# A change to a kernel

A Trainium2 kernel in raw Bass for eight cores. Each change is traced through the code before it is run; then its result is given, and at the end why.

## The inputs

From the reference program:

~~~python
D_MODEL = 2048
BATCH = 8
SEQ = 2048
DEPTH = 1
GM_WIDTH = 2048
CHUNK = 128
GM_GROUPS = 16
GM_GROUP_DIM = GM_WIDTH // GM_GROUPS
MLA_HEADS = 16
Q_LORA = 512
KV_LORA = 256
QK_NOPE = 128
QK_ROPE = 64
V_HEAD = 128
ROPE_THETA = 10000.0
Q_BLOCK = 128
D_FF = 5632
CONV_W = 3
EPS = 1e-6
N_MOD = 6
IN_SIZES = (GM_WIDTH, GM_WIDTH, Q_LORA, KV_LORA, QK_ROPE, D_MODEL, D_MODEL)
IN_COLS = sum(IN_SIZES)
IN_SPLITS = tuple(int(s) for s in np.cumsum(IN_SIZES)[:-1])
kernel_name = "hybrid_gmlp_mla_convffn_block"
def setup_inputs(seed: int = 0) -> dict:
    key = jax.random.key(seed)
    ks = jax.random.split(key, 32)
    f32 = jnp.float32
    nrm = lambda k, shape, s: jax.random.normal(k, shape, f32) * s
    gain = lambda k, n: 1.0 + 0.02 * jax.random.normal(k, (n,), f32)
    offset = jax.random.randint(ks[2], (BATCH, 1), 0, 4096, dtype=jnp.int32)
    positions = (jnp.arange(SEQ, dtype=jnp.int32)[None, :] + offset).astype(jnp.int32)
    return {
        "x": nrm(ks[0], (BATCH, SEQ, D_MODEL), 1.0),
        "c": nrm(ks[1], (BATCH, D_MODEL), 1.0),
        "positions": positions,
        "w_ada": nrm(ks[3], (D_MODEL, N_MOD * D_MODEL), 0.5 * D_MODEL ** -0.5),
        "b_ada": nrm(ks[4], (N_MOD * D_MODEL,), 0.01),
        "pre_norm1_g": gain(ks[5], D_MODEL),
        "w_in": nrm(ks[6], (D_MODEL, IN_COLS), D_MODEL ** -0.5),
        "gm_ln_g": gain(ks[7], GM_WIDTH),
        "gm_ln_b": nrm(ks[8], (GM_WIDTH,), 0.01),
        "gm_w_s": nrm(ks[9], (GM_GROUPS, CHUNK, CHUNK), CHUNK ** -0.5),
        "gm_b_s": 1.0 + 0.02 * jax.random.normal(ks[10], (GM_GROUPS, CHUNK), f32),
        "w_branch_a": nrm(ks[11], (GM_WIDTH, D_MODEL), GM_WIDTH ** -0.5),
        "q_norm_g": gain(ks[12], Q_LORA),
        "w_uq": nrm(ks[13], (Q_LORA, MLA_HEADS * (QK_NOPE + QK_ROPE)), Q_LORA ** -0.5),
        "kv_norm_g": gain(ks[14], KV_LORA),
        "w_ukv": nrm(ks[15], (KV_LORA, MLA_HEADS * (QK_NOPE + V_HEAD)), KV_LORA ** -0.5),
        "w_branch_b": nrm(ks[16], (MLA_HEADS * V_HEAD, D_MODEL), (MLA_HEADS * V_HEAD) ** -0.5),
        "w_out": nrm(ks[17], (D_MODEL, D_MODEL), D_MODEL ** -0.5),
        "post_norm1_g": gain(ks[18], D_MODEL),
        "pre_norm2_g": gain(ks[19], D_MODEL),
        "w_up": nrm(ks[20], (D_MODEL, 2 * D_FF), D_MODEL ** -0.5),
        "conv_w": nrm(ks[21], (CONV_W, 2 * D_FF), CONV_W ** -0.5),
        "conv_b": nrm(ks[22], (2 * D_FF,), 0.01),
        "w_down": nrm(ks[23], (D_FF, D_MODEL), D_FF ** -0.5),
        "post_norm2_g": gain(ks[24], D_MODEL),
    }
~~~

## The kernel

This version passes the check below. Parts that the changes do not touch are left out, as marked.

~~~python
import numpy as np
import concourse.bass as bass
import concourse.mybir as mybir
from concourse.bass_utils import run_bass_kernel_spmd
F32 = mybir.dt.float32
BF16 = mybir.dt.bfloat16
I32 = mybir.dt.int32
AF = mybir.ActivationFunctionType
ALU = mybir.AluOpType
AX = mybir.AxisListType
SIZE = {F32: 4, I32: 4, BF16: 2}
D = 2048
S = 2048
KC = D // 128
NB = 2
NT = S // NB
NTT = NT // 128
EPS = 1e-6
D_FF = 5632
FC = D_FF // 128
C_BADA, C_G1, C_G2, C_GP1, C_GP2, C_LNG, C_LNB, C_QG, C_KVG, C_C, C_CW, C_CB = (
    0, 96, 112, 128, 144, 160, 176, 192, 196, 198, 214, 478)
C_INV, C_SGN, C_NPI, C_NPS = 566, 567, 568, 569
NCOL = 570
class Mem:
    def __init__(self, n):
        self.ws = np.full(n, -1, np.int64)
        self.wv = np.zeros(n, np.int64)
        self.rd = {}
class Prog:
    ENG = ("pe", "act", "dve", "pool", "sp")
    def __init__(self, nc):
        self.nc = nc
        self.ops = {e: [] for e in self.ENG}
        self.sems = {e: nc.alloc_semaphore("s_" + e) for e in self.ENG}
        self.cnt = {e: 0 for e in self.ENG}
        self.waited = {e: {} for e in self.ENG}
        self.semobj = {self.sems[e].num: self.sems[e] for e in self.ENG}
        self.mem = {}
        self.idx = {}
        self.dcnt = {}
        self.dsems = {}
    def dsem(self, name):
        if name not in self.dsems:
            s = self.nc.alloc_semaphore("d_" + name)
            self.dsems[name] = s
            self.semobj[s.num] = s
            self.dcnt[s.num] = 0
        return self.dsems[name].num
# ... lines 50 to 76 left out
        lo = (int(a.offset) % ap[0][0] + offs) * es
# ... lines 78 to 81 left out
    def _deps(self, eng, reads, writes):
        need = {}
        def add(sems, vals):
            for s in np.unique(sems):
                if s >= 0:
                    v = int(vals[sems == s].max())
                    need[int(s)] = max(need.get(int(s), 0), v)
# ... lines 89 to 105 left out
        for s, v in need.items():
            if w.get(s, 0) < v:
                waits.append((s, v))
                w[s] = v
        return waits
    def _mark(self, sem, val, reads, writes):
        for a in reads:
            m, i, _ = self.where(a)
            if sem not in m.rd:
                m.rd[sem] = np.zeros(len(m.ws), np.int64)
            m.rd[sem][i] = np.maximum(m.rd[sem][i], val)
        for a in writes:
            m, i, _ = self.where(a)
            m.ws[i] = sem
            m.wv[i] = val
            for vals in m.rd.values():
                vals[i] = 0
    def op(self, eng, fn, reads=(), writes=()):
        waits = self._deps(eng, reads, writes)
        self.cnt[eng] += 1
        sem = self.sems[eng].num
        self.ops[eng].append((waits, fn, (sem, 1)))
        self._mark(sem, self.cnt[eng], reads, writes)
    def dma(self, eng, name, fn, reads=(), writes=()):
        sem = self.dsem(name)
        waits = self._deps(eng, reads, writes)
        w = self.waited[eng]
        if w.get(sem, 0) < self.dcnt[sem]:
            waits.append((sem, self.dcnt[sem]))
            w[sem] = self.dcnt[sem]
        self.dcnt[sem] += 16
        self.ops[eng].append((waits, fn, (sem, 16)))
        self._mark(sem, self.dcnt[sem], reads, writes)
    def wait_stores(self, eng, names):
        waits = [(self.dsem(n), self.dcnt[self.dsem(n)]) for n in names]
        self.ops[eng].append((waits, None, None))
    def emit(self):
        nc, ops, semobj = self.nc, self.ops, self.semobj
        def run(e, lst):
            for waits, fn, inc in lst:
                for s, v in waits:
                    e.wait_ge(semobj[s], v)
                if fn is None:
                    continue
                ins = fn(e)
                if inc is not None:
                    ins.then_inc(semobj[inc[0]], inc[1])
        with nc.Block() as block:
            @block.tensor
            def _(e):
                run(e, ops["pe"])
            @block.scalar
            def _(e):
                run(e, ops["act"])
            @block.vector
            def _(e):
                run(e, ops["dve"])
            @block.gpsimd
            def _(e):
                run(e, ops["pool"])
            @block.sync
            def _(e):
                run(e, ops["sp"])
class WPool:
    def __init__(self, P, nc, nslots, elems):
        self.P = P
        self.slots = [nc.alloc_sbuf_tensor("wslot%d" % i, [128, elems], BF16) for i in range(nslots)]
        self.plan = []
        self.issued = 0
        self.cur = 0
        self.live = 1
    def declare(self, tag, src, kc, ncols):
        self.plan.append((tag, src, kc, ncols))
    def _issue(self, i):
        tag, src, kc, ncols = self.plan[i]
        s = i % len(self.slots)
        dst = self.slots[s][:, 0:kc * ncols].rearrange("p (k o) -> p k o", k=kc)
        self.P.dma("pool", "w%d" % s, lambda e, dst=dst, src=src: e.dma_start(out=dst, in_=src), writes=[dst])
    def next(self, tag):
        i = self.cur
        assert self.plan[i][0] == tag, (self.plan[i][0], tag)
        while self.issued < min(len(self.plan), i + 1 + len(self.slots) - self.live):
            self._issue(self.issued)
            self.issued += 1
        self.cur += 1
        _, _, kc, ncols = self.plan[i]
        s = i % len(self.slots)
        return self.slots[s][:, 0:kc * ncols].rearrange("p (k o) -> p k o", k=kc)
O_U, O_V, O_QL, O_KVL, O_KPE, O_GA, O_GB = 0, 2048, 4096, 4608, 4864, 4928, 6976
SCALE = float(192 ** -0.5)
PI = float(np.pi)
def build():
    nc = bass.Bass("TRN2", target_bir_lowering=False)
    P = Prog(nc)
    dt = lambda name, shape, ty, kind: nc.dram_tensor(name, shape, ty, kind=kind).ap()
    x_d = dt("x", [S, D], F32, "ExternalInput")
    pos_d = dt("pos", [1, S], I32, "ExternalInput")
    cols_d = dt("cols", [128, NCOL], F32, "ExternalInput")
    w_ada_d = dt("w_ada", [D, 6 * D], F32, "ExternalInput")
    w_in_d = dt("w_in", [D, 9024], F32, "ExternalInput")
    wsT_d = dt("wsT", [128, 16, 128], F32, "ExternalInput")
    bs_d = dt("bs", [1, 2048], F32, "ExternalInput")
    w_ag_d = dt("w_ag", [D, 2 * D], F32, "ExternalInput")
    w_bg_d = dt("w_bg", [D, 2 * D], F32, "ExternalInput")
    w_lat_d = dt("w_lat", [D, 1024], F32, "ExternalInput")
    w_pair_d = dt("w_pair", [8, 128, 3072], F32, "ExternalInput")
    w_out_d = dt("w_out", [D, D], F32, "ExternalInput")
    w_up2_d = dt("w_up2", [D, 2 * D_FF], F32, "ExternalInput")
    w_down_d = dt("w_down", [D_FF, D], F32, "ExternalInput")
    out_d = dt("out", [S, D], F32, "ExternalOutput")
    gg_d = nc.dram_tensor("gg_scr", [2, D], F32).ap()
    sb = lambda name, shape, ty: nc.alloc_sbuf_tensor("sb_" + name, shape, ty)
    cols = sb("cols", [128, NCOL], F32)
    modc = sb("modc", [128, 96], F32)
    prm = sb("prm", [128, 4, KC], F32)
    scb = sb("scb", [128, KC], BF16)
    ident = sb("ident", [128, 128], BF16)
    ones = sb("ones", [128, 128], BF16)
    maskneg = sb("maskneg", [128, 128], BF16)
    stat = sb("stat", [128, 256], F32)
    epsc = sb("epsc", [128, 1], F32)
    halo = sb("halo", [128, 2 * FC, 2], F32)
    big = sb("big", [128, 32768], BF16)
    mrg = sb("mrg", [128, KC, NT], BF16)
    scr = sb("scr", [128, 12288], BF16)
    xtr = sb("xtr", [128, 10240], BF16)
    kvgT = sb("kvgT", [128, 2, S], BF16)
    kpe_dup = sb("kpe_dup", [128, S], BF16)
    ps = [nc.alloc_psum_tensor("ps%d" % i, [128, 512], F32) for i in range(8)]
    wp = WPool(P, nc, 3, KC * 512)
    hT = big[:, 0:16384].rearrange("p (k t) -> p k t", k=KC)
    A3 = big[:, 16384:32768].rearrange("p (n c) -> p n c", n=8)
    A4 = big[:, 16384:32768].rearrange("p (n g q) -> p n g q", n=8, g=16)
    oT = big[:, 16384:32768].rearrange("p (h t) -> p h t", h=16)
    xs = [scr[:, 0:4096].bitcast(F32), scr[:, 4096:8192].bitcast(F32)]
    xn = [scr[:, 8192:10240], scr[:, 10240:12288]]
    WmT = scr[:, 0:2048].rearrange("p (g q) -> p g q", g=16)
    bsb = scr[:, 2048:6144].bitcast(F32).rearrange("p (g q) -> p g q", g=16)
    Cg = scr[:, 6144:10240].bitcast(F32).rearrange("p (g q) -> p g q", g=16)
    tmpb = [scr[:, 10240:10752], scr[:, 11264:11776]]
    tmpf = [scr[:, 10240:11264].bitcast(F32), scr[:, 11264:12288].bitcast(F32)]
    junkv = scr[:, 10240:12288]
    sqb = [scr[:, 0:512], scr[:, 512:1024]]
    posi = scr[:, 2048:4096].bitcast(I32)
    angf = scr[:, 4096:6144].bitcast(F32)
    targ = scr[:, 6144:8192].bitcast(F32)
    QnT = [scr[:, 0:1024], scr[:, 1024:2048]]
    Qr = [scr[:, 2048:3072], scr[:, 3072:4096]]
    ptile = [scr[:, 8192 + 512 * k:8192 + 512 * (k + 1)] for k in range(4)]
    rec = scr[:, 10240:11264].bitcast(F32)
    rt1 = scr[:, 11264:12288].bitcast(F32)
    qgT = xtr[:, 0:4096].rearrange("p (c t) -> p c t", c=4)
    cos2 = xtr[:, 4096:5120]
    sin_s = xtr[:, 5120:6144]
    KV = ((scr[:, 4096:6144], scr[:, 6144:8192].rearrange("p (k d) -> p k d", k=16)),
          (xtr[:, 6144:8192], xtr[:, 8192:10240].rearrange("p (k d) -> p k d", k=16)))
    gg1b = xtr[:, 0:4096].bitcast(F32)
    y1 = big[:, :].bitcast(F32).rearrange("p (n o) -> p n o", n=8)
    hb = [scr[:, 2080 * i:2080 * i + 2052].bitcast(F32) for i in range(2)]
    yb = [scr[:, 4160 + 1024 * i:5184 + 1024 * i].bitcast(F32) for i in range(2)]
    sgb = scr[:, 6208:6720]
    y2a = mrg[:, :, :].rearrange("p k t -> p (k t)").bitcast(F32).rearrange("p (q n o) -> p q n o", q=2, n=8)
    y2b = scr[:, 0:8192].bitcast(F32).rearrange("p (n o) -> p n o", n=8)
    y2c = big[:, 16384:24576].bitcast(F32).rearrange("p (n o) -> p n o", n=8)
    x1t = [big[:, 24576 + 4096 * i:28672 + 4096 * i].bitcast(F32) for i in range(2)]
    gg2c = [scr[:, 8192:9216].bitcast(F32), scr[:, 9216:10240].bitcast(F32)]
    def gT(f):
        if f < 32:
            return big[:, f * NT:(f + 1) * NT]
        if f < 42:
            return xtr[:, (f - 32) * NT:(f - 31) * NT]
        return scr[:, 10240 + (f - 42) * NT:10240 + (f - 41) * NT]
    rot = {"n": 0, "lo": 4, "cnt": 4}
    def gbank():
        b = rot["lo"] + rot["n"] % rot["cnt"]
        rot["n"] += 1
        return ps[b][:, :]
    prot = {"n": 0}
    def pbank():
        b = 1 + prot["n"] % 7
        prot["n"] += 1
        return ps[b][:, :]
    def mm(out, pairs, reads):
        def go(e):
            for k, (a, b) in enumerate(pairs):
                ins = e.matmul(out, lhsT=a, rhs=b, start=(k == 0), stop=(k == len(pairs) - 1))
            return ins
        P.op("pe", go, reads=reads, writes=[out])
    def act(out, in_, func, reads=(), writes=(), **kw):
        extra = [kw[k] for k in ("scale", "bias") if k in kw and not isinstance(kw[k], float)]
        acc = [kw["accum_out"]] if "accum_out" in kw else []
        P.op("act", lambda e: e.activation(out=out, in_=in_, func=func, **kw),
             reads=[in_] + extra + list(reads), writes=[out] + acc + list(writes))
    def tt(out, in0, in1, op, eng="dve"):
        P.op(eng, lambda e: e.tensor_tensor(out=out, in0=in0, in1=in1, op=op), reads=[in0, in1], writes=[out])
    def ts(out, in0, s1, s2, op0, op1=None, eng="dve"):
        extra = [s for s in (s1, s2) if s is not None and not isinstance(s, float)]
        kw = {} if op1 is None else {"op1": op1}
        P.op(eng, lambda e: e.tensor_scalar(out=out, in0=in0, scalar1=s1, scalar2=s2, op0=op0, **kw),
             reads=[in0] + extra, writes=[out])
    def stt(out, in0, s, in1, op0, op1):
        extra = [] if isinstance(s, float) else [s]
        P.op("dve", lambda e: e.scalar_tensor_tensor(out=out, in0=in0, scalar=s, in1=in1, op0=op0, op1=op1),
             reads=[in0, in1] + extra, writes=[out])
    def copy(out, in_, eng="dve"):
        P.op(eng, lambda e: e.tensor_copy(out=out, in_=in_), reads=[in_], writes=[out])
    def recip(out, in_):
        P.op("dve", lambda e: e.reciprocal(out=out, in_=in_), reads=[in_], writes=[out])
    def wsrc(w_d, c0, ncols):
        return w_d[:, c0:c0 + ncols].rearrange("(k p) o -> p k o", p=128)
    def consts(plan):
        if plan:
            return
        P.op("pool", lambda e: e.memset(epsc[:, :], EPS), writes=[epsc[:, :]])
        P.op("pool", lambda e: e.memset(ones[:, :], 1.0), writes=[ones[:, :]])
        P.dma("sp", "cols", lambda e: e.dma_start(out=cols[:, :], in_=cols_d), writes=[cols[:, :]])
        f = xtr[:, 0:256].bitcast(F32)
        P.op("pool", lambda e: e.memset(f, 1.0), writes=[f])
        P.op("pool", lambda e: e.affine_select(out=f, in_=f, pattern=[[-1, 128]], compare_op=ALU.is_equal, fill=0.0,
                                               base=0, channel_multiplier=1), reads=[f], writes=[f])
        copy(ident[:, :], f, "pool")
        m = xtr[:, 256:512].bitcast(F32)
        P.op("pool", lambda e: e.memset(m, 0.0), writes=[m])
        P.op("pool", lambda e: e.affine_select(out=m, in_=m, pattern=[[1, 128]], compare_op=ALU.is_ge, fill=-30000.0,
                                               base=0, channel_multiplier=-1), reads=[m], writes=[m])
        copy(maskneg[:, :], m, "pool")
        P.op("pool", lambda e: e.memset(halo[:, :, :], 0.0), writes=[halo[:, :, :]])
        act(scb[:, :], cols[:, C_C:C_C + KC], AF.Silu)
    def ada(plan, j):
        if plan:
            wp.declare(("ada", j), wsrc(w_ada_d, j * 512, 512), KC, 512)
            return
        wv = wp.next(("ada", j))
        out = gbank()
        def go(e):
            for oc in range(4):
                for kc in range(KC):
                    ins = e.matmul(out[:, oc:oc + 1], lhsT=wv[:, kc, oc * 128:(oc + 1) * 128], rhs=scb[:, kc:kc + 1],
                                   start=(kc == 0), stop=(kc == KC - 1))
            return ins
        P.op("pe", go, reads=[wv, scb[:, :]], writes=[out])
        tt(modc[:, 4 * j:4 * j + 4], out[:, 0:4], cols[:, C_BADA + 4 * j:C_BADA + 4 * j + 4], ALU.add)
    def mod_in(sl):
        c = 16 + 48 * sl
        stt(prm[:, 2 * sl, :], modc[:, c:c + KC], 1.0, cols[:, C_G1 + 16 * sl:C_G1 + 16 * sl + KC], ALU.add, ALU.mult)
    def mod_gate(sl):
        c = 32 + 48 * sl
        out = prm[:, 2 * sl + 1, :]
        tt(out, modc[:, c:c + KC], cols[:, C_GP1 + 16 * sl:C_GP1 + 16 * sl + KC], ALU.mult)
        P.dma("sp", "gg", lambda e: e.dma_start(out=gg_d[sl:sl + 1, :].rearrange("o (k p) -> p (o k)", p=128), in_=out,
                                                 allow_slow_non_contiguous=True),
              reads=[out], writes=[("gg", sl)])
    def gscale(sl, kc):
        return prm[:, 2 * sl, kc:kc + 1]
    def gshift(sl, kc):
        return modc[:, 48 * sl + kc:48 * sl + kc + 1]
    def rstd(out, sq, n):
        act(out, sq, AF.Sqrt, scale=1.0 / n, bias=epsc[:, 0:1])
        recip(out, out)
    def turn(src, b, sl, dst, n):
        for half in range(2):
            pv = ps[2 * b + half][:, :].bitcast(BF16)
            def tr(e, half=half, pv=pv):
                for k in range(8):
                    kc = half * 8 + k
                    ins = e.transpose(out=pv[:, k * 128:(k + 1) * 128], in_=src[:, kc * 128:(kc + 1) * 128], identity=ident[:, :])
                return ins
            P.op("pe", tr, reads=[src, ident[:, :]], writes=[pv])
            for k in range(8):
# ... lines 375 to 378 left out
                else:
                    ts(o, i, gscale(sl, kc), gshift(sl, kc), ALU.mult, ALU.add)
    def load_x(n, r0, src_d, keys=()):
        b = n % 2
        P.dma("sp", "xs%d" % b, lambda e: e.dma_start(out=xs[b], in_=src_d[r0:r0 + 128, :]), reads=list(keys), writes=[xs[b]])
# ... lines 384 to 386 left out
        def stage_a(i):
            b = i % 2
            load_x(i, blk * NT + i * 128, x_d)
            sq, rs = stat[:, 2 * b:2 * b + 1], stat[:, 2 * b + 1:2 * b + 2]
            act(xn[b], xs[b], AF.Square, accum_out=sq)
            rstd(rs, sq, D)
            ts(xn[b], xs[b], rs, None, ALU.mult)
# ... lines 394 to 398 left out
    def gmlp_setup(plan):
# ... lines 400 to 406 left out
        for q4 in range(4):
            out = ps[q4][:, :]
            def go(e, q4=q4, out=out):
                for k in range(4):
                    ins = e.matmul(out[:, k * 128:(k + 1) * 128], lhsT=ones[:, :], rhs=WmT[:, q4 * 4 + k, :], start=True, stop=True)
                return ins
# ... lines 413 to 416 left out
    def vphase(plan, blk):
        for j in range(4):
            if plan:
                wp.declare(("v", blk, j), wsrc(w_in_d, O_V + j * 512, 512), KC, 512)
                continue
            wv = wp.next(("v", blk, j))
            for n in range(8):
                out = gbank()
                h = hT[:, :, n * 128:(n + 1) * 128]
                mm(out, [(h[:, kc, :], wv[:, kc, :]) for kc in range(KC)], [wv, h])
                act(A3[:, n, j * 512:(j + 1) * 512], out, AF.Gelu_apprx_tanh)
    def mixing(plan):
        if plan:
            return
        def c6(n):
            c = 32 + 6 * (n % 3)
            return [stat[:, c + k:c + k + 1] for k in range(6)]
        def a_act(n):
            s1, s2 = c6(n)[:2]
            act(junkv, A3[:, n, :], AF.Identity, accum_out=s1)
            act(junkv, A3[:, n, :], AF.Square, accum_out=s2)
        def a_dve1(n):
            s1, s2, mu, var, rsd, nb = c6(n)
            ts(mu, s1, 1.0 / 2048, None, ALU.mult)
            tt(var, mu, mu, ALU.mult)
            stt(var, s2, 1.0 / 2048, var, ALU.mult, ALU.subtract)
        def a_sqrt(n):
            s1, s2, mu, var, rsd, nb = c6(n)
            act(rsd, var, AF.Sqrt, scale=1.0, bias=epsc[:, 0:1])
        def a_dve2(n):
            s1, s2, mu, var, rsd, nb = c6(n)
            recip(rsd, rsd)
            stt(nb, mu, -1.0, rsd, ALU.mult, ALU.mult)
        def b_norm_mm(n):
            s1, s2, mu, var, rsd, nb = c6(n)
            ts(A3[:, n, :], A3[:, n, :], rsd, nb, ALU.mult, ALU.add)
            for q4 in range(4):
                out = ps[4 * (n % 2) + q4][:, :]
                def go(e, q4=q4, out=out):
                    for k in range(4):
                        g = q4 * 4 + k
                        ins = e.matmul(out[:, k * 128:(k + 1) * 128], lhsT=A3[:, n, g * 128:(g + 1) * 128],
                                       rhs=WmT[:, g, :], start=True, stop=True)
                    return ins
                P.op("pe", go, reads=[A3[:, n, q4 * 512:(q4 + 1) * 512], WmT], writes=[out])
        def b_ev(n):
            for q4 in range(4):
                copy(A4[:, n, 4 * q4:4 * q4 + 4, :].rearrange("p g q -> p (g q)"), ps[4 * (n % 2) + q4][:, :])
# ... lines 465 to 493 left out
    def branch(plan, blk, which):
        w_d = w_ag_d if which == "a" else w_bg_d
        for j in range(8):
            if plan:
                wp.declare((which, blk, j), wsrc(w_d, j * 512, 512), KC, 512)
            else:
                wv = wp.next((which, blk, j))
                for oc in range(2):
                    o = j * 2 + oc
                    for t in range(2):
                        pg, py = gbank(), gbank()
                        tf = tmpf[t]
                        h = hT[:, :, t * 512:(t + 1) * 512]
                        mm(pg, [(wv[:, kc, 256 + oc * 128:256 + (oc + 1) * 128], h[:, kc, :]) for kc in range(KC)], [wv, h])
                        act(tf, pg, AF.Sigmoid)
                        src = [A4[:, 4 * t:4 * t + 4, g, :] if which == "a" else oT[:, g, t * 512:(t + 1) * 512] for g in range(16)]
                        mm(py, [(wv[:, g, oc * 128:(oc + 1) * 128], src[g]) for g in range(16)], [wv] + src)
                        mo = mrg[:, o, t * 512:(t + 1) * 512]
                        if which == "a":
                            tt(mo, py, tf, ALU.mult)
                        else:
                            tt(tf, py, tf, ALU.mult)
                            tt(mo, mo, tf, ALU.add)
            if blk == 0 and j % 2 == 1:
                ada(plan, (12 if which == "a" else 20) + j // 2)
    def rope_tables(T0):
        P.dma("sp", "posi", lambda e: e.dma_start(out=posi, in_=pos_d[:, T0:T0 + NT].partition_broadcast(128)), writes=[posi])
        copy(angf, posi)
        ts(angf, angf, cols[:, C_INV:C_INV + 1], None, ALU.mult)
        HI = 6.28125
        LO = float(2 * np.pi - 6.28125)
        ts(targ, angf, float(1 / (2 * np.pi)), None, ALU.mult)
        copy(posi, targ)
        copy(targ, posi)
        stt(angf, targ, -HI, angf, ALU.mult, ALU.add)
        stt(angf, targ, -LO, angf, ALU.mult, ALU.add)
        ts(angf, angf, -PI, PI, ALU.max, ALU.min)
        act(sin_s, angf, AF.Sin, scale=cols[:, C_SGN:C_SGN + 1])
        ts(targ, angf, PI / 2, 2 * PI, ALU.is_gt, ALU.mult)
        stt(targ, angf, PI / 2, targ, ALU.add, ALU.subtract)
        ts(targ, targ, -PI, PI, ALU.max, ALU.min)
        act(cos2, targ, AF.Sin)
    def latents(plan, blk):
        T0 = blk * NT
        wblk = []
        wp.live = 2
        for j in range(2):
            if plan:
                wp.declare(("lat", blk, j), wsrc(w_lat_d, j * 512, 512), KC, 512)
            else:
                wblk.append(wp.next(("lat", blk, j)))
        wp.live = 1
        if plan:
            return
        wq, wk = wblk
        for t in range(2):
            h = hT[:, :, t * 512:(t + 1) * 512]
            tsl = slice(t * 512, (t + 1) * 512)
            asl = slice(T0 + t * 512, T0 + (t + 1) * 512)
            def norm(nch, w, gcol, dst, bank, tf, n):
                def total(c):
                    P.op("pe", lambda e: e.matmul(bank, lhsT=ones[:, :], rhs=sqb[c % 2], start=(c == 0), stop=(c == nch - 1)),
                         reads=[ones[:, :], sqb[c % 2]], writes=[bank])
                for c in range(nch):
                    out = gbank()
                    mm(out, [(w[:, kc, c * 128:(c + 1) * 128], h[:, kc, :]) for kc in range(KC)], [w, h])
                    act(sqb[c % 2], out, AF.Square)
                    act(dst(c), out, AF.Copy, scale=cols[:, gcol + c:gcol + c + 1])
                    if c >= 1:
                        total(c - 1)
                total(nch - 1)
                act(tf, bank, AF.Sqrt, scale=1.0 / n, bias=epsc[:, 0:1])
                recip(tf, tf)
                for c in range(nch):
                    tt(dst(c), dst(c), tf, ALU.mult)
            norm(4, wq, C_QG, lambda c: qgT[:, c, tsl], ps[2][:, :], tmpf[0], 512)
            norm(2, wk, C_KVG, lambda c: kvgT[:, c, asl], ps[3][:, :], tmpf[1], 256)
            if t == 0:
                rope_tables(T0)
            pr_, psw = gbank(), gbank()
            for out, c0 in ((pr_, 256), (psw, 384)):
                mm(out, [(wk[:, kc, c0:c0 + 128], h[:, kc, :]) for kc in range(KC)], [wk, h])
            tt(tmpf[0], pr_, cos2[:, tsl], ALU.mult)
            tt(tmpf[1], psw, sin_s[:, tsl], ALU.mult)
            tt(kpe_dup[:, asl], tmpf[0], tmpf[1], ALU.add)
    def attention(plan, blk):
        T0 = blk * NT
        nk512 = (T0 + NT) // 512
        for pr in range(8):
            if plan:
                wp.declare(("pair", blk, pr), w_pair_d[pr].rearrange("p (k o) -> p k o", k=1), 1, 3072)
                if blk == 0 and pr % 2 == 1:
                    ada(True, 16 + pr // 2)
                continue
            rot["lo"], rot["cnt"] = 5, 3
            if pr == 0:
                P.op("pool", lambda e: e.memset(Qr[0][64:128, :], 0.0), writes=[Qr[0]])
                P.op("pool", lambda e: e.memset(Qr[1][0:64, :], 0.0), writes=[Qr[1]])
            w = wp.next(("pair", blk, pr))[:, 0, :]
            qn = w[:, 0:1024].rearrange("p (k o) -> p k o", k=4)
            qr = w[:, 1024:1536].rearrange("p (k o) -> p k o", k=4)
            qs = w[:, 1536:2048].rearrange("p (k o) -> p k o", k=4)
            kn = w[:, 2048:2560].rearrange("p (k o) -> p k o", k=2)
            vv = w[:, 2560:3072].rearrange("p (k o) -> p k o", k=2)
            for t in range(2):
                tsl = slice(t * 512, (t + 1) * 512)
                q = qgT[:, :, tsl]
                for hd in range(2):
                    out = pbank()
                    mm(out, [(qn[:, c, hd * 128:(hd + 1) * 128], q[:, c, :]) for c in range(4)], [qn, q])
                    copy(QnT[hd][:, tsl], out)
                pr_, psw = pbank(), pbank()
                for out, wsel in ((pr_, qr), (psw, qs)):
                    mm(out, [(wsel[:, c, :], q[:, c, :]) for c in range(4)], [wsel, q])
                tt(rt1, pr_, cos2[:, tsl], ALU.mult)
                tt(rec, psw, sin_s[:, tsl], ALU.mult)
                for hd in range(2):
                    p0 = 64 * hd
                    tt(Qr[hd][p0:p0 + 64, tsl], rt1[p0:p0 + 64, :], rec[p0:p0 + 64, :], ALU.add)
            for hd in range(2):
                for kt in range(nk512):
                    out, kv = pbank(), kvgT[:, :, kt * 512:(kt + 1) * 512]
                    mm(out, [(kn[:, c, hd * 128:(hd + 1) * 128], kv[:, c, :]) for c in range(2)], [kn, kv])
                    copy(KV[hd][0][:, kt * 512:(kt + 1) * 512], out)
            for kb0 in range(0, 4 * nk512, 2):
                out, kv = pbank(), kvgT[:, :, kb0 * 128:(kb0 + 2) * 128]
                def mmv(e, out=out, kv=kv, vv=vv):
                    for i in range(2):
                        for c in range(2):
                            ins = e.matmul(out[:, i * 256:(i + 1) * 256], lhsT=kv[:, c, i * 128:(i + 1) * 128], rhs=vv[:, c, :],
                                           start=(c == 0), stop=(c == 1))
                    return ins
                P.op("pe", mmv, reads=[vv, kv], writes=[out])
                for hd in range(2):
                    act(KV[hd][1][:, kb0:kb0 + 2, :], out.rearrange("p (i h d) -> p i h d", i=2, h=2)[:, :, hd, :], AF.Copy)
            for hd in range(2):
                h = 2 * pr + hd
                Kh, Vh = KV[hd]
                pend = []
                cnt = 0
                def finalize(t, po, psm):
                    recip(rec, psm)
                    tt(oT[:, h, t * 512:(t + 1) * 512], po, rec, ALU.mult)
                def emit_pend(ent):
                    f, rds, po, psm, fin = ent
                    P.op("pe", f, reads=rds, writes=[po, psm])
                    if fin is not None:
                        finalize(fin, po, psm)
                for t in range(2):
                    qa = (T0 + 512 * t) // 128
                    nkb = qa + 4
                    po, psm = (ps[2][:, :], ps[3][:, :]) if t == 0 else (ps[1][:, :], ps[4][:, :])
                    for kb in range(nkb):
                        i = kb - qa
                        c0 = 128 * i if i > 0 else 0
                        qsl = slice(t * 512 + c0, (t + 1) * 512)
                        out = gbank()
                        pt = ptile[cnt % 4][:, c0:512]
                        cnt += 1
                        ks = slice(kb * 128, (kb + 1) * 128)
                        def mms(e, out=out, i=i, c0=c0, qsl=qsl, ks=ks, hd=hd, Kh=Kh):
                            e.matmul(out[:, c0:512], lhsT=Kh[:, ks], rhs=QnT[hd][:, qsl], start=True, stop=False)
                            ins = e.matmul(out[:, c0:512], lhsT=kpe_dup[:, ks], rhs=Qr[hd][:, qsl], start=False, stop=(i < 0))
                            if i >= 0:
                                ins = e.matmul(out[:, c0:c0 + 128], lhsT=ident[:, :], rhs=maskneg[:, :], start=False, stop=True)
                            return ins
                        P.op("pe", mms, reads=[Kh[:, ks], kpe_dup[:, ks], QnT[hd][:, qsl], Qr[hd][:, qsl], ident[:, :], maskneg[:, :]],
                             writes=[out])
                        act(pt, out[:, c0:512], AF.Exp, scale=SCALE)
                        def mmo(e, kb=kb, c0=c0, pt=pt, nkb=nkb, po=po, psm=psm, Vh=Vh):
                            e.matmul(po[:, c0:512], lhsT=Vh[:, kb, :], rhs=pt, start=(kb == 0), stop=(kb == nkb - 1))
                            return e.matmul(psm[:, c0:512], lhsT=ones[:, :], rhs=pt, start=(kb == 0), stop=(kb == nkb - 1))
                        pend.append((mmo, [Vh[:, kb, :], pt, ones[:, :]], po, psm, t if kb == nkb - 1 else None))
                        if len(pend) > 2:
                            emit_pend(pend.pop(0))
                for ent in pend:
                    emit_pend(ent)
            if blk == 0 and pr % 2 == 1:
                ada(False, 16 + pr // 2)
            rot["lo"], rot["cnt"] = 4, 4
    def sumsq(bank, c):
        act(bank, bank, AF.Square, accum_out=stat[:, c:c + 1])
    def row_rstd(c, n):
        rs = stat[:, c:c + 1]
        part = stat[:, c:c + n]
        P.op("dve", lambda e: e.tensor_reduce(out=rs, in_=part, axis=AX.X, op=ALU.add), reads=[part], writes=[rs])
        rstd(rs, rs, D)
        return rs
    def load_gg1(plan):
        if not plan:
            P.dma("sp", "gg1", lambda e: e.dma_start(out=gg1b, in_=gg_d[0:1, :].partition_broadcast(128)),
                  reads=[("gg", 0)], writes=[gg1b])
    def wout_phase(plan, blk):
        T0 = blk * NT
        wp.live = 2
        wv = [None] * 4
        for j in range(4):
            if plan:
                wp.declare(("wo", blk, j), wsrc(w_out_d, j * 512, 512), KC, 512)
        if plan:
            wp.live = 1
            return
        def part(j, n):
            out, m = gbank(), mrg[:, :, n * 128:(n + 1) * 128]
            mm(out, [(m[:, kc, :], wv[j][:, kc, :]) for kc in range(KC)], [wv[j], m])
            tt(y1[:, n, j * 512:(j + 1) * 512], out, gg1b[:, j * 512:(j + 1) * 512], ALU.mult)
            sumsq(out, 64 + 4 * n + j)
        def finish(n):
            b, r0 = n % 2, T0 + n * 128
            stt(xs[b], y1[:, n, :], row_rstd(64 + 4 * n, 4), xs[b], ALU.mult, ALU.add)
            P.dma("sp", "st%d" % b, lambda e: e.dma_start(out=out_d[r0:r0 + 128, :], in_=xs[b]), reads=[xs[b]], writes=[("x1", r0)])
            sq = stat[:, 96 + n:97 + n]
            act(xn[b], xs[b], AF.Square, accum_out=sq)
            rstd(sq, sq, D)
            ts(xn[b], xs[b], sq, None, ALU.mult)
            if n + 2 < NTT:
                load_x(n, r0 + 256, x_d)
        load_x(0, T0, x_d)
        load_x(1, T0 + 128, x_d)
        wp.live = 1
        for j in range(2):
            wv[j] = wp.next(("wo", blk, j))
            for n in range(NTT):
                part(j, n)
        wp.live = 2
        wv[2], wv[3] = wp.next(("wo", blk, 2)), wp.next(("wo", blk, 3))
        wp.live = 1
        for n in range(NTT):
            part(2, n)
# ... lines 723 to 727 left out
    def ffn_up(plan, blk):
        nj = FC // 2
        for j in range(nj):
            if plan:
                wp.declare(("up", blk, j), wsrc(w_up2_d, j * 512, 512), KC, 512)
        if plan:
            return
# ... lines 735 to 737 left out
        def cell(wv, j, f2, t):
            f = 2 * j + f2
            h = mrg[:, :, t * 512:(t + 1) * 512]
            for gv in range(2):
                out, ch, c0 = gbank(), f + FC * gv, f2 * 256 + gv * 128
                mm(out, [(wv[:, kc, c0:c0 + 128], h[:, kc, :]) for kc in range(KC)], [wv, h])
                if t == 0 and blk == 1:
                    copy(hb[gv][:, 0:2], halo[:, ch, :])
                new = hb[gv][:, 2 + t * 512:514 + t * 512]
                act(new, out, AF.Copy)
                act(yb[gv], out, AF.Identity, scale=cols[:, C_CW + 176 + ch:C_CW + 177 + ch], bias=cols[:, C_CB + ch:C_CB + ch + 1])
                for tap in (1, 0):
                    stt(yb[gv], hb[gv][:, tap + t * 512:tap + 512 + t * 512], cols[:, C_CW + 88 * tap + ch:C_CW + 88 * tap + ch + 1],
# ... lines 751 to 760 left out
    def ffn_down(plan, blk):
        T0 = blk * NT
        for oq in range(4):
# ... lines 764 to 767 left out
            for q in range(4):
# ... lines 769 to 773 left out
                for n in range(NTT):
                    out = ps[n][:, :]
                    g = [gT(11 * q + k)[:, n * 128:(n + 1) * 128] for k in range(11)]
                    def go(e, out=out, g=g, wv=wv, q=q):
                        for k in range(11):
                            ins = e.matmul(out, lhsT=g[k], rhs=wv[:, k, :], start=(q == 0 and k == 0), stop=(q == 3 and k == 10))
                        return ins
# ... lines 781 to 787 left out
    def out_tile(n, r0):
        b = n % 2
        xt = x1t[b]
        P.dma("sp", "xt%d" % b, lambda e: e.dma_start(out=xt, in_=out_d[r0:r0 + 128, :]), reads=[("x1", r0)], writes=[xt])
        rs = row_rstd(64 + 4 * n, 4)
        for oq in range(4):
            y = y2a[:, oq, n, :] if oq < 2 else (y2b if oq == 2 else y2c)[:, n, :]
            xq = xt[:, oq * 512:(oq + 1) * 512]
            stt(xq, y, rs, xq, ALU.mult, ALU.add)
        P.dma("sp", "so%d" % b, lambda e: e.dma_start(out=out_d[r0:r0 + 128, :], in_=xt), reads=[xt], writes=[("x1", r0)])
# ... lines 798 to 803 left out
        for blk in range(NB):
# ... lines 805 to 828 left out
def _col(v):
    v = np.asarray(v, dtype=np.float32).reshape(-1, 128)
    return np.ascontiguousarray(v.T)
# ... lines 832 to 840 left out
    for pr in range(8):
# ... lines 842 to 850 left out
    def fuse(wb, g0):
        return np.ascontiguousarray(np.concatenate(
            [np.concatenate([wb[:, j * 256:(j + 1) * 256], w_in[:, g0 + j * 256:g0 + (j + 1) * 256]], axis=1) for j in range(8)], axis=1))
# ... lines 854 to 887 left out
def kernel(**inputs):
    nc = build()
    maps = make_in_maps(inputs, list(range(8)))
    res = run_bass_kernel_spmd(nc, maps, core_ids=list(range(8)))
    return np.stack([np.asarray(r["out"], dtype=np.float32) for r in res.results], axis=0)
~~~

## The check

Each version is built for the chip and then run in the instruction-level simulator with its race detector on. The run must end, and the outputs must be finite and agree with the reference within bounds. A version can fail by a data race, a semaphore race, a deadlock, NaN or inf, wrong values, a read of memory that it has not written, or a refusal by the build. The simulator fills memory that was never written with NaN and refuses most reads of bytes that still belong to an earlier tile.

## Change 1, to the kernel above

~~~diff
--- before.py
+++ after.py
@@ -228,7 +228,7 @@
     big = sb("big", [128, 32768], BF16)
     mrg = sb("mrg", [128, KC, NT], BF16)
     scr = sb("scr", [128, 12288], BF16)
-    xtr = sb("xtr", [128, 10240], BF16)
+    xtr = sb("xtr", [128, 10272], BF16)
     kvgT = sb("kvgT", [128, 2, S], BF16)
     kpe_dup = sb("kpe_dup", [128, S], BF16)
     ps = [nc.alloc_psum_tensor("ps%d" % i, [128, 512], F32) for i in range(8)]
@@ -250,15 +250,15 @@
     angf = scr[:, 4096:6144].bitcast(F32)
     targ = scr[:, 6144:8192].bitcast(F32)
     QnT = [scr[:, 0:1024], scr[:, 1024:2048]]
-    Qr = [scr[:, 2048:3072], scr[:, 3072:4096]]
-    ptile = [scr[:, 8192 + 512 * k:8192 + 512 * (k + 1)] for k in range(4)]
-    rec = scr[:, 10240:11264].bitcast(F32)
-    rt1 = scr[:, 11264:12288].bitcast(F32)
+    Qr = [[oT[:, 14, :], oT[:, 15, :]], [scr[:, 2048:3072], scr[:, 3072:4096]]]
+    ptile = [scr[:, 8208 + 512 * k:8208 + 512 * (k + 1)] for k in range(4)]
+    on = scr[:, 10256:10768].rearrange("p (s d) -> p s d", s=4)
+    rt1 = scr[:, 10768:11792].bitcast(F32)
     qgT = xtr[:, 0:4096].rearrange("p (c t) -> p c t", c=4)
     cos2 = xtr[:, 4096:5120]
     sin_s = xtr[:, 5120:6144]
-    KV = ((scr[:, 4096:6144], scr[:, 6144:8192].rearrange("p (k d) -> p k d", k=16)),
-          (xtr[:, 6144:8192], xtr[:, 8192:10240].rearrange("p (k d) -> p k d", k=16)))
+    KV = ((scr[:, 4096:6144], scr[:, 6144:8208].rearrange("p (k d) -> p k d", k=16)),
+          (xtr[:, 6144:8192], xtr[:, 8192:10256].rearrange("p (k d) -> p k d", k=16)))
     gg1b = xtr[:, 0:4096].bitcast(F32)
     y1 = big[:, :].bitcast(F32).rearrange("p (n o) -> p n o", n=8)
     hb = [scr[:, 2080 * i:2080 * i + 2052].bitcast(F32) for i in range(2)]
@@ -579,98 +579,147 @@
     def attention(plan, blk):
         T0 = blk * NT
         nk512 = (T0 + NT) // 512
-        for pr in range(8):
-            if plan:
+        if plan:
+            for pr in range(8):
                 wp.declare(("pair", blk, pr), w_pair_d[pr].rearrange("p (k o) -> p k o", k=1), 1, 3072)
-                if blk == 0 and pr % 2 == 1:
-                    ada(True, 16 + pr // 2)
-                continue
-            rot["lo"], rot["cnt"] = 5, 3
-            if pr == 0:
-                P.op("pool", lambda e: e.memset(Qr[0][64:128, :], 0.0), writes=[Qr[0]])
-                P.op("pool", lambda e: e.memset(Qr[1][0:64, :], 0.0), writes=[Qr[1]])
-            w = wp.next(("pair", blk, pr))[:, 0, :]
-            qn = w[:, 0:1024].rearrange("p (k o) -> p k o", k=4)
-            qr = w[:, 1024:1536].rearrange("p (k o) -> p k o", k=4)
-            qs = w[:, 1536:2048].rearrange("p (k o) -> p k o", k=4)
-            kn = w[:, 2048:2560].rearrange("p (k o) -> p k o", k=2)
-            vv = w[:, 2560:3072].rearrange("p (k o) -> p k o", k=2)
-            for t in range(2):
+                if blk == 0 and (pr in (2, 4, 6) or pr == 7):
+                    ada(True, 16 + (pr - 1) // 2)
+            return
+        for i in range(2):
+            for z in (Qr[0][i], Qr[1][i]):
+                half = z[64:128, :] if i == 0 else z[0:64, :]
+                P.op("pool", lambda e, half=half: e.memset(half, 0.0), writes=[z])
+            one = KV[i][1][:, :, 128:129]
+            P.op("pool", lambda e, one=one: e.memset(one, 1.0), writes=[one, Qr[0][0], Qr[0][1], Qr[1][0], Qr[1][1]])
+        wcur = {}
+        def weights(pr):
+            if pr not in wcur:
+                w = wp.next(("pair", blk, pr))[:, 0, :]
+                wcur[pr] = [w[:, a:b].rearrange("p (k o) -> p k o", k=k) for a, b, k in
+                            ((0, 1024, 4), (1024, 1536, 4), (1536, 2048, 4), (2048, 2560, 2), (2560, 3072, 2))]
+            return wcur[pr]
+        def gen(h):
+            pr, hd = h // 2, h % 2
+            Kh, Vh = KV[hd]
+            dsl = slice(hd * 128, (hd + 1) * 128)
+            def nope(t):
+                qn = weights(pr)[0]
+                out, q = gbank(), qgT[:, :, t * 512:(t + 1) * 512]
+                mm(out, [(qn[:, c, dsl], q[:, c, :]) for c in range(4)], [qn, q])
+                copy(QnT[hd][:, t * 512:(t + 1) * 512], out)
+            def rope(t):
                 tsl = slice(t * 512, (t + 1) * 512)
                 q = qgT[:, :, tsl]
-                for hd in range(2):
-                    out = pbank()
-                    mm(out, [(qn[:, c, hd * 128:(hd + 1) * 128], q[:, c, :]) for c in range(4)], [qn, q])
-                    copy(QnT[hd][:, tsl], out)
-                pr_, psw = pbank(), pbank()
-                for out, wsel in ((pr_, qr), (psw, qs)):
-                    mm(out, [(wsel[:, c, :], q[:, c, :]) for c in range(4)], [wsel, q])
+                pr_, psw = gbank(), gbank()
+                for out, w in ((pr_, weights(pr)[1]), (psw, weights(pr)[2])):
+                    mm(out, [(w[:, c, :], q[:, c, :]) for c in range(4)], [w, q])
                 tt(rt1, pr_, cos2[:, tsl], ALU.mult)
-                tt(rec, psw, sin_s[:, tsl], ALU.mult)
-                for hd in range(2):
-                    p0 = 64 * hd
-                    tt(Qr[hd][p0:p0 + 64, tsl], rt1[p0:p0 + 64, :], rec[p0:p0 + 64, :], ALU.add)
-            for hd in range(2):
-                for kt in range(nk512):
-                    out, kv = pbank(), kvgT[:, :, kt * 512:(kt + 1) * 512]
-                    mm(out, [(kn[:, c, hd * 128:(hd + 1) * 128], kv[:, c, :]) for c in range(2)], [kn, kv])
-                    copy(KV[hd][0][:, kt * 512:(kt + 1) * 512], out)
-            for kb0 in range(0, 4 * nk512, 2):
-                out, kv = pbank(), kvgT[:, :, kb0 * 128:(kb0 + 2) * 128]
-                def mmv(e, out=out, kv=kv, vv=vv):
-                    for i in range(2):
+                tt(psw, psw, sin_s[:, tsl], ALU.mult)
+                for i in range(2):
+                    p0 = 64 * i
+                    tt(Qr[pr % 2][i][p0:p0 + 64, tsl], rt1[p0:p0 + 64, :], psw[p0:p0 + 64, :], ALU.add)
+            def keys(kt):
+                kn = weights(pr)[3]
+                out, kv = gbank(), kvgT[:, :, kt * 512:(kt + 1) * 512]
+                mm(out, [(kn[:, c, dsl], kv[:, c, :]) for c in range(2)], [kn, kv])
+                copy(Kh[:, kt * 512:(kt + 1) * 512], out)
+            def values(kt):
+                vv = weights(pr)[4]
+                out, kv = gbank(), kvgT[:, :, kt * 512:(kt + 1) * 512]
+                def go(e):
+                    for i in range(4):
                         for c in range(2):
-                            ins = e.matmul(out[:, i * 256:(i + 1) * 256], lhsT=kv[:, c, i * 128:(i + 1) * 128], rhs=vv[:, c, :],
+                            ins = e.matmul(out[:, i * 128:(i + 1) * 128], lhsT=kv[:, c, i * 128:(i + 1) * 128], rhs=vv[:, c, dsl],
                                            start=(c == 0), stop=(c == 1))
                     return ins
-                P.op("pe", mmv, reads=[vv, kv], writes=[out])
-                for hd in range(2):
-                    act(KV[hd][1][:, kb0:kb0 + 2, :], out.rearrange("p (i h d) -> p i h d", i=2, h=2)[:, :, hd, :], AF.Copy)
-            for hd in range(2):
-                h = 2 * pr + hd
-                Kh, Vh = KV[hd]
-                pend = []
-                cnt = 0
-                def finalize(t, po, psm):
-                    recip(rec, psm)
-                    tt(oT[:, h, t * 512:(t + 1) * 512], po, rec, ALU.mult)
-                def emit_pend(ent):
-                    f, rds, po, psm, fin = ent
-                    P.op("pe", f, reads=rds, writes=[po, psm])
-                    if fin is not None:
-                        finalize(fin, po, psm)
-                for t in range(2):
-                    qa = (T0 + 512 * t) // 128
-                    nkb = qa + 4
-                    po, psm = (ps[2][:, :], ps[3][:, :]) if t == 0 else (ps[1][:, :], ps[4][:, :])
-                    for kb in range(nkb):
-                        i = kb - qa
-                        c0 = 128 * i if i > 0 else 0
-                        qsl = slice(t * 512 + c0, (t + 1) * 512)
-                        out = gbank()
-                        pt = ptile[cnt % 4][:, c0:512]
-                        cnt += 1
-                        ks = slice(kb * 128, (kb + 1) * 128)
-                        def mms(e, out=out, i=i, c0=c0, qsl=qsl, ks=ks, hd=hd, Kh=Kh):
-                            e.matmul(out[:, c0:512], lhsT=Kh[:, ks], rhs=QnT[hd][:, qsl], start=True, stop=False)
-                            ins = e.matmul(out[:, c0:512], lhsT=kpe_dup[:, ks], rhs=Qr[hd][:, qsl], start=False, stop=(i < 0))
-                            if i >= 0:
-                                ins = e.matmul(out[:, c0:c0 + 128], lhsT=ident[:, :], rhs=maskneg[:, :], start=False, stop=True)
-                            return ins
-                        P.op("pe", mms, reads=[Kh[:, ks], kpe_dup[:, ks], QnT[hd][:, qsl], Qr[hd][:, qsl], ident[:, :], maskneg[:, :]],
-                             writes=[out])
-                        act(pt, out[:, c0:512], AF.Exp, scale=SCALE)
-                        def mmo(e, kb=kb, c0=c0, pt=pt, nkb=nkb, po=po, psm=psm, Vh=Vh):
-                            e.matmul(po[:, c0:512], lhsT=Vh[:, kb, :], rhs=pt, start=(kb == 0), stop=(kb == nkb - 1))
-                            return e.matmul(psm[:, c0:512], lhsT=ones[:, :], rhs=pt, start=(kb == 0), stop=(kb == nkb - 1))
-                        pend.append((mmo, [Vh[:, kb, :], pt, ones[:, :]], po, psm, t if kb == nkb - 1 else None))
-                        if len(pend) > 2:
-                            emit_pend(pend.pop(0))
-                for ent in pend:
-                    emit_pend(ent)
-            if blk == 0 and pr % 2 == 1:
-                ada(False, 16 + pr // 2)
-            rot["lo"], rot["cnt"] = 4, 4
+                P.op("pe", go, reads=[vv, kv], writes=[out])
+                act(Vh[:, 4 * kt:4 * kt + 4, 0:128], out.rearrange("p (i d) -> p i d", i=4), AF.Copy)
+            work = [lambda t=t: nope(t) for t in range(2)]
+            if hd == 0:
+                work += [lambda t=t: rope(t) for t in range(2)]
+            for kt in range(nk512):
+                work += [lambda kt=kt: keys(kt), lambda kt=kt: values(kt)]
+            return work
+        pend, late = [], []
+        ocnt = [0]
+        def scores(h, t, kb, qa, k):
+            hd = h % 2
+            i = kb - qa
+            c0 = 128 * i if i > 0 else 0
+            qsl = slice(t * 512 + c0, (t + 1) * 512)
+            out, pt = gbank(), ptile[k % 4]
+            ks = slice(kb * 128, (kb + 1) * 128)
+            Kh, Qh, Rh = KV[hd][0][:, ks], QnT[hd][:, qsl], Qr[h // 2 % 2][hd][:, qsl]
+            kp = kpe_dup[:, ks]
+            def go(e):
+                e.matmul(out[:, c0:512], lhsT=Kh, rhs=Qh, start=True, stop=False)
+                ins = e.matmul(out[:, c0:512], lhsT=kp, rhs=Rh, start=False, stop=(i < 0))
+                if i >= 0:
+                    ins = e.matmul(out[:, c0:c0 + 128], lhsT=ident[:, :], rhs=maskneg[:, :], start=False, stop=True)
+                return ins
+            P.op("pe", go, reads=[Kh, kp, Qh, Rh, ident[:, :], maskneg[:, :]], writes=[out])
+            act(pt[:, c0:512], out[:, c0:512], AF.Exp, scale=SCALE)
+            return pt, max(i, 0)
+        def attend(h, t, kb, nkb, pt, s0, po):
+            v = KV[h % 2][1][:, kb, :]
+            def go(e):
+                for s in range(s0, 4):
+                    ins = e.matmul(po[s // 2][:, s % 2 * 256:s % 2 * 256 + 129], lhsT=pt[:, s * 128:(s + 1) * 128], rhs=v,
+                                   start=(kb == 0 and s % 2 == 0), stop=(kb == nkb - 4 + s), skip_group_check=True)
+                return ins
+            P.op("pe", go, reads=[pt[:, s0 * 128:512], v], writes=po)
+            if kb == nkb - 1:
+                for b in range(2):
+                    o3 = po[b].rearrange("p (s c) -> p s c", s=2)
+                    rs = stat[:, 48 + 2 * b:50 + 2 * b]
+                    recip(rs.unsqueeze(2), o3[:, :, 128:129])
+                    tt(on[:, 2 * b:2 * b + 2, :], o3[:, :, 0:128], rs.unsqueeze(2).broadcast_to([128, 2, 128]), ALU.mult)
+                late.append([3, lambda: turn_o(h, t)])
+        def turn_o(h, t):
+            out = gbank().bitcast(BF16)[:, 0:512]
+            def go(e):
+                for s in range(4):
+                    ins = e.transpose(out=out[:, s * 128:(s + 1) * 128], in_=on[:, s, :], identity=ident[:, :])
+                return ins
+            P.op("pe", go, reads=[on[:, :, :], ident[:, :]], writes=[out])
+            copy(oT[:, h, t * 512:(t + 1) * 512], out)
+        def step():
+            for ent in late:
+                ent[0] -= 1
+            while late and late[0][0] <= 0:
+                late.pop(0)[1]()
+        wp.live = 2
+        for w in gen(0):
+            w()
+        k = 0
+        for h in range(16):
+            nxt = gen(h + 1) if h < 15 else []
+            steps = sum((T0 + 512 * t) // 128 + 4 for t in range(2))
+            done, total = 0, len(nxt)
+            for t in range(2):
+                qa = (T0 + 512 * t) // 128
+                nkb = qa + 4
+                po = [ps[2 * (ocnt[0] % 2)][:, :], ps[2 * (ocnt[0] % 2) + 1][:, :]]
+                ocnt[0] += 1
+                for kb in range(nkb):
+                    pt, s0 = scores(h, t, kb, qa, k)
+                    k += 1
+                    pend.append((h, t, kb, nkb, pt, s0, po))
+                    if len(pend) > 2:
+                        attend(*pend.pop(0))
+                    step()
+                    done += 1
+                    while nxt and len(nxt) > (steps - 2 - done) * total / steps:
+                        nxt.pop(0)()
+            while nxt:
+                nxt.pop(0)()
+            if blk == 0 and h % 4 == 3:
+                ada(False, 16 + h // 4)
+        wp.live = 1
+        while pend:
+            attend(*pend.pop(0))
+        while late:
+            late.pop(0)[1]()
     def sumsq(bank, c):
         act(bank, bank, AF.Square, accum_out=stat[:, c:c + 1])
     def row_rstd(c, n):
~~~

### Trace

1. Hunks in order.
   - `xtr` grows from 10240 to 10272 bf16.
   - `Qr` becomes two pairs of buffers, the first on `oT[:, 14]` and `oT[:, 15]`.
   - `ptile` moves to scr 8208, `on` takes 10256:10768, and `rt1` takes 10768:11792. `rec` goes away.
   - The V halves of `KV` become 129 wide.
   - `attention` is rewritten. `gen(h)` lists the projections of a head and runs them between the score steps of the head before it.
   - Scores use banks 4..7 through `gbank`. The outputs use `po` on banks 0..3, with queries on partitions, and the row sum comes from V column 128.
   - `turn_o` transposes `on` into oT.
   - `wp.live` is 2 during the phase, and the `ada` blocks move in the plan.

2. Space. In bytes per partition: wslots 49152, big 65536, mrg 32768, scr 24576, xtr 20544, kvgT 8192, kpe_dup 4096. The small tensors are cols 2280, modc 384, prm 256, scb 32, ident, ones and maskneg 768, stat 1024, epsc 4, halo 704. The sum is 210316 against about 212992, so it fits. V is 16 × 129 = 2064, so 6144:8208 and 8192:10256 match. ptile ends at 8208 + 2048 = 10256, where `on` begins.

3. Weight order. The plan for blk 0 is pair0, 1, 2, ada16, 3, 4, ada17, 5, 6, ada18, 7, ada19. At run time `weights(2)` is called first by gen(4) during h=3, then `ada(False, 16 + h // 4)` at the end of h=3 asks for 16. h=7 gives pair4 then 17, h=11 gives pair6 then 18, and h=15 gives 19 after pair7 (taken at h=13). The assertion holds. With live 2 and three slots, `next(i)` issues up to i+1, which lands on slot i-2. For pair3 after pair2 and ada16, the slot of pair2 is refilled, and gen(5), its last user, was emitted in h=4. The DMA names the slot in `writes`, so the reads are waited for.

4. Do projections of h+1 overwrite what h-1 still needs? They share KV[hd] and QnT[hd]. The last attends of h-1 leave `pend` at trips 0 and 1 of h. For blk 0 with total 8 and steps 12, after trip 0 the limit is 9·8/12 = 6, so two `nope` calls run, touching QnT only; the scores of h-1 are already emitted. `values` comes later than trip 1 in every case (total 6: limit 4.5, again the two nopes; blk 1: 12 against 10.7 and 10 against 8.9, two each). Program order is right, and the tracked reads give the waits.

5. Qr on oT. Pair 6 (heads 12, 13) is the last even pair. Heads 14 and 15 use Qr[1], so `turn_o(14)` writes oT 14 after all its Qr readers were emitted. Rope writes only rows p0..p0+63, and the pool memset supplies the other half at the start of each block, after A4's readers through `writes=[z]`. Every row is written before pair 0 reads it.

6. Ones column: the pool sets `KV[i][1][:, :, 128:129]`, and `act(Vh[..., 0:128])` leaves it alone. FFN's gT reuses xtr, but the memset runs again in each block.

7. Accumulation. At kb=0, `s0` is 0 in both blocks (i ≤ 0), so all four s run. s=0 starts and clears the bank; s=1 writes columns 256:385 without start, finds its bits clear and overwrites. The Trainium skill's PSUM page gives this as a working idiom for disjoint columns. Later trips add. For t=0, blk 0, kb=3, only s=3 runs, and stop at kb == nkb-4+s fits the causal end of each s. `writes=po` names both whole banks, so the next start in a bank waits for the reciprocal and the multiply that read it.

8. Operands. `tt(psw, psw, sin_s)` and the division each have one PSUM input, and the PSUM result is fp32. `tt(Qr…)` mixes SBUF and PSUM from the same partitions. The V write at a 129-element pitch is aligned to 2 bytes. The transposes are bf16 in even blocks of 128. `stat` 48..51 overlaps mixing's 48 and 49, but that phase is earlier and tracked.

9. `on` has one buffer. The last attend for (h,t) is at trip 1 of the next group; the counter goes 3, 2, 1, 0, so `turn_o` is emitted at trip 3. The next writer comes at trip 1 of the group after, and each group has at least 4 trips. Order holds. The ptile ring has 4 slots with at most 3 pending.

10. Does `turn_o` meet a bank in use? It names only `[:, 0:512]` bf16, bytes 0..1023 of the bank. Take blk 0, h odd with a rope in `nxt`, t=0. After trip 0 come nope0 and nope1; after trip 1 (limit 5.33) rope0; after trip 2 (limit 4.67) rope1. At trip 3 the allocations going back from `turn_o` are score3, psw, pr_, score2. So the bank is the one of score2, with c0=256, whose Exp reads bytes 1024..2047. The attend emitted at trip 3 waits only for the Exp of trip 1, and pr_ of rope1 likewise. No printed wait ties the transpose to the Exp of trip 2 if `where` counts bytes alone. If `where` or `_deps` widens PSUM to a bank, the wait exists. Those lines are left out (partly), so this cannot be settled here.

11. How close would that be in time? Between score2 and the transposes, PE runs eight 512-column matmuls of rope1, score3 and two attends: by the skill's matmul rate, well over 1.7 µs. An Exp of 256 columns takes about 0.4 to 0.5 µs by the ScalarE figures, and it waits only for score2. In time the two do not overlap, and the bytes are disjoint; only a check of order by bank would complain. At other firings (for example blk 0, h even, t=0: score1, c0=128) the ranges overlap and are tracked.

12. Weighing. Values, slots, plan order, accumulation and space all close. The riskiest new access is the half-bank write of `turn_o` against the Exp of score2 in blk 0; what softens it is the rope1 matmuls and score3 ahead of it on PE, not a visible wait. A bank conflict is the leading way to fail. The forecast is a pass, with that doubt kept.

Verdict before the run: it passes the check (chance of passing: 66 in 100).

### Result

The version passed the check. It also gave the right result on a Trainium2 chip.

## Why change 1 passed

A near version failed with a data race:

~~~text
RaceCondition: Serialization hazard (Pool instruction with Q7 core 0 writing SBUF partitions 64-79 then Pool instruction with Q7 core 4 writing SBUF partitions 64-79): the earlier instruction is Pool instruction #52 and engine Pool is only synchronized with Pool instructions through #25 when the current instruction issues; two Q7 cores both reading, or both writing, the same 16 SBUF partitions at the same time can corrupt data and hang the Pool engine (seen on trn2 hardware). Make the Pool engine wait for the earlier instruction's completion before it issues the current one.
Earlier instruction:
[cut]
~~~

From that version to this one:

~~~diff
--- before.py
+++ after.py
@@ -591,5 +591,5 @@
                 P.op("pool", lambda e, half=half: e.memset(half, 0.0), writes=[z])
             one = KV[i][1][:, :, 128:129]
-            P.op("pool", lambda e, one=one: e.memset(one, 1.0), writes=[one])
+            P.op("pool", lambda e, one=one: e.memset(one, 1.0), writes=[one, Qr[0][0], Qr[0][1], Qr[1][0], Qr[1][1]])
         wcur = {}
         def weights(pr):
@@ -689,4 +689,5 @@
             while late and late[0][0] <= 0:
                 late.pop(0)[1]()
+        wp.live = 2
         for w in gen(0):
             w()
@@ -715,4 +716,5 @@
             if blk == 0 and h % 4 == 3:
                 ada(False, 16 + h // 4)
+        wp.live = 1
         while pend:
             attend(*pend.pop(0))
~~~

The easiest place to break is the new Pool sequence at the head of `attention`. For i = 0 two memsets write `z[64:128, :]`; the ones memset on `KV[i][1][:, :, 128:129]` follows, over 128 partitions from 0. Q7 cores are counted from an operand's start partition (settled fact), so partitions 64-79 belong to core 0 in the half memsets and to core 4 in the ones memset. The two touch different bytes, so a byte dependency alone orders nothing.

The line that holds it is `writes=[one, Qr[0][0], Qr[0][1], Qr[1][0], Qr[1][1]]`. It declares buffers the memset does not touch, so `_deps` (partly left out) finds the half memsets as earlier writers and Pool waits on its own semaphore. With `writes=[one]` the near run reported core 0, then core 4, writing 64-79, with Pool synchronized only through #25 while the earlier write was #52. Likely #52 is an i = 0 half memset. The rule is the message's; the Trainium skill's GPSIMD page likewise says consecutive Pool instructions are no barrier between cores.

The other differing lines set `wp.live`. With it at 1, `next` for ada 16 would issue into the slot of pair 2 before `gen(5)` reads it (read from the code; the near run, which lacked these lines, is shown only with the race). For i = 1 the half starts at 0, so the core maps agree. The kernel before the change had halves on disjoint partitions and no ones memset.

The trace in hindsight. The forecast was right, but it missed the place the near run broke. Step 6 noted only that "the pool sets" the column, and no step asked why that memset lists four `Qr` buffers in `writes`. Step 3 did close the `wp.live` risk.

Step 12 is false: "The riskiest new access is the half-bank write of `turn_o`"; the near run puts it at the ones memset behind the half memsets. Step 11, "it waits only for score2", is false: the Exp also sits in ScalarE's FIFO behind earlier work. The earlier attend that reads its `ptile` slot is ahead of score2 on PE, so that adds no later wait.

Step 10 rested on left-out `where` and `_deps` lines; its bank arithmetic recounts correctly. The simulator reported no race there and the chip result was right; whether any line orders it stays open.

To carry over. When a change adds Pool compute instructions whose operands start at different partitions but share some, check that Pool waits for the earlier one, even where the bytes differ; a `writes` list naming untouched buffers may be that wait.
